# A change to a kernel

A Trainium2 kernel in Tile. Each change is traced through the code before it is run; then its result is given, and at the end why.

## The inputs

From the reference program:

~~~python
D_MODEL = 1024
BATCH = 1
SEQ = 128
DEPTH = 2
DEC_BATCH = 1
DEC_SEQ = 256
PAST_LEN = 128
GRID_W = 64
NA_HEADS = 8
NA_DH = 64
NA_ROWS = 8
NA_COLS = 16
NA_QCOL_BLOCK = 16
NA_KCOL_BLOCK = 32
DIFF_HEADS = 4
DIFF_DH = 64
RET_HEADS = 8
RET_DH = 64
RET_CHUNK = 128
LRU_WIDTH = 512
LRU_BLOCKS = 8
LRU_CONV = 4
LRU_C = 8.0
N_BRANCH = 4
BRANCH_W = 512
D_FF = 4 * D_MODEL
ROPE_BASE = 10000.0
QUERY_BLOCK = 128
EPS = 1e-6
NEG_INF = -1e30
NA_W = NA_HEADS * NA_DH
DIFF_QK_W = 2 * DIFF_HEADS * DIFF_DH
DIFF_V_W = DIFF_HEADS * 2 * DIFF_DH
RET_W = RET_HEADS * RET_DH
IN_WIDTHS = (NA_W, NA_W, NA_W, DIFF_QK_W, DIFF_QK_W, DIFF_V_W, RET_W, RET_W, RET_W, RET_W, LRU_WIDTH, LRU_WIDTH, N_BRANCH * D_MODEL)
IN_WIDTH = sum(IN_WIDTHS)
kernel_name = "hybrid_flow_backbone_ctx_prefix_step"
~~~

The reference program's inputs, by name, type and shape:

~~~text
x_prompt: float32 [1, 128, 1024]
x_sample: float32 [1, 256, 1024]
cache_na_k: float32 [1, 2, 8, 128, 64]
cache_na_v: float32 [1, 2, 8, 128, 64]
cache_diff_k: float32 [1, 2, 2, 4, 128, 64]
cache_diff_v: float32 [1, 2, 4, 128, 128]
state_ret_fwd: float32 [1, 2, 8, 64, 64]
state_ret_bwd: float32 [1, 2, 8, 64, 64]
state_lru_fwd: float32 [1, 2, 512]
state_lru_bwd: float32 [1, 2, 512]
c: float32 [1, 1024]
c_ctx: float32 [1024]
ada_w: float32 [2, 1024, 6144]
ada_b: float32 [2, 6144]
norm_mix_pre: float32 [2, 1024]
norm_mix_post: float32 [2, 1024]
norm_ffn_pre: float32 [2, 1024]
norm_ffn_post: float32 [2, 1024]
w_in: float32 [2, 1024, 10240]
na_rpb: float32 [2, 8, 15, 31]
diff_lq1: float32 [2, 64]
diff_lk1: float32 [2, 64]
diff_lq2: float32 [2, 64]
diff_lk2: float32 [2, 64]
diff_norm: float32 [2, 128]
ret_theta_fwd: float32 [2, 8]
ret_theta_bwd: float32 [2, 8]
ret_norm: float32 [2, 512]
lru_conv_w: float32 [2, 4, 512]
lru_conv_b: float32 [2, 512]
lru_wa_fwd: float32 [2, 8, 64, 64]
lru_ba_fwd: float32 [2, 512]
lru_wx_fwd: float32 [2, 8, 64, 64]
lru_bx_fwd: float32 [2, 512]
lru_lam_fwd: float32 [2, 512]
lru_wa_bwd: float32 [2, 8, 64, 64]
lru_ba_bwd: float32 [2, 512]
lru_wx_bwd: float32 [2, 8, 64, 64]
lru_bx_bwd: float32 [2, 512]
lru_lam_bwd: float32 [2, 512]
w_branch: float32 [2, 4, 512, 1024]
w_out: float32 [2, 1024, 1024]
mlp_w1: float32 [2, 1024, 4096]
mlp_w2: float32 [2, 4096, 1024]
~~~

## The kernel

This version passes the check below. Parts that the changes do not touch are left out, as marked.

~~~python
import math
from contextlib import ExitStack
import numpy as np
import concourse.bass as bass
import concourse.tile as tile
from concourse import mybir
from concourse._compat import with_exitstack
F32 = mybir.dt.float32
F32R = mybir.dt.float32r
AF = mybir.ActivationFunctionType
ALU = mybir.AluOpType
PSUM = bass.MemoryType.PSUM
DRAM = bass.MemoryType.DRAM
DEPTH = 2
D = 1024
KT = D // 128
NTOK = 384
EPS = 1e-6
GELU_C = math.sqrt(2.0 / math.pi)
C_ID, C_ROT, C_MASK, C_COS, C_SIN, C_REL, C_IO, C_ZF, C_ZB, C_END = (
    0, 128, 256, 320, 576, 832, 1216, 1472, 1473, 1474)
R_MIX, R_FFN, R_CB, R_CW, R_BAF, R_BXF, R_LF, R_BAB, R_BXB, R_LB, R_SF, R_SB, R_RN, R_DN, R_END = (
# ... lines 23 to 49 left out
class Clock:
    HOP = 0.08
    def __init__(self):
        self.eng = dict(PE=0.0, ACT=0.0, DVE=0.0, POOL=0.0, SP=0.0, DMA=0.0)
        self.ready, self.used, self.slots = {}, {}, {}
    def alloc(self, t, tag, bufs):
        live = self.slots.setdefault(tag, [])
        free = 0.0
        if len(live) >= bufs:
            old = min(live, key=lambda n: self.used[n])
            live.remove(old)
            free = self.used[old]
        live.append(t.name)
        self.ready[t.name] = self.used[t.name] = free
        return t
    def at(self, needs):
        return max((x if isinstance(x, float) else self.ready.get(x.name, 0.0) + self.HOP for x in needs), default=0.0)
    def free(self, tag, bufs, n):
        u = sorted(self.used[x] for x in self.slots.get(tag, []))
        u = [0.0] * (bufs - len(u)) + u
        return u[n - 1]
    def note(self, eng, cost, outs, ins, dma=0.0):
        s = self.eng[eng]
        for a in ins:
# ... lines 74 to 77 left out
        self.eng[eng] = e
# ... lines 79 to 86 left out
def _size(a):
    n = 1
    for s in a.shape[1:]:
        n *= s
    return n
class Engine:
    def __init__(self, clock, raw, key):
        self.clock, self.raw, self.key = clock, raw, key
    def __getattr__(self, name):
        f = getattr(self.raw, name)
        def call(*a, **k):
            r = f(*a, **k)
            aps = [x for x in (*a, *k.values()) if hasattr(x, "space")]
            outs = [aps[0]]
            if "accum_out" in k:
                outs.append(k["accum_out"])
            if name == "tensor_tensor_reduce":
                outs.append(aps[-1])
            self.clock.note(self.key, self.cost(name, aps, k), outs, aps[1:], self.moved(name, aps))
            return r
        return call
    def moved(self, name, aps):
        if name != "dma_start":
            return 0.0
        return _size(aps[0]) * aps[0].shape[0] * 4 / 330e3
    def cost(self, name, aps, k):
# ... lines 113 to 133 left out
        return 0.07 + n / 960
def run(gen):
    for _ in gen:
        pass
@with_exitstack
def hybrid_flow_kernel(ctx: ExitStack, tc: tile.TileContext, I, O):
    nc = tc.nc
    cp = ctx.enter_context(tc.tile_pool(name="cp", bufs=1))
    wp = ctx.enter_context(tc.tile_pool(name="wp", bufs=1))
    sp = ctx.enter_context(tc.tile_pool(name="sp", bufs=1))
    ps = ctx.enter_context(tc.tile_pool(name="ps", bufs=1, space=PSUM))
    dp = ctx.enter_context(tc.tile_pool(name="dp", bufs=1, space=DRAM))
    ctx.enter_context(tc.manual_schedule())
    clock = Clock()
    ACT, DVE, POOL = (Engine(clock, e, k) for e, k in ((nc.scalar, "ACT"), (nc.vector, "DVE"), (nc.gpsimd, "POOL")))
    PE, SP = Engine(clock, nc.tensor, "PE"), Engine(clock, nc.sync, "SP")
    act, dve, pool, mm = ACT.activation, DVE, POOL, PE.matmul
    BUFS = {"raw": 2, "wh": 3, "wl": 3}
    def wtile(shape, dt, tag):
        return clock.alloc(wp.tile(shape, dt, tag=tag, name=tag, bufs=BUFS[tag]), tag, BUFS[tag])
    def stile(shape, tag, bufs, dt=F32):
        return clock.alloc(sp.tile(shape, dt, tag=tag, name=tag, bufs=bufs), tag, bufs)
    def ctile(tag):
        return stile([128, 392], tag, 4)
    def tmp():
        return stile([128, 392], "tmp", 9)
    def half():
        return stile([128, 512], "half", 4)
    def big():
        return stile([128, 1024], "big", 4)
    def small(n, tag="small", bufs=24):
        return stile([128, n], tag, bufs)
    NB = dict(y=6, mm=2)
    def bank(tag="y"):
        return clock.alloc(ps.tile([128, 512], F32, tag=tag, name=tag, bufs=NB[tag]), tag, NB[tag])
    cst = cp.tile([128, C_END], F32, name="cst")
# ... lines 170 to 175 left out
    def transpose(out, in_, n=128):
        PE.transpose(out, in_, ident[0:n, 0:n])
    condT = cp.tile([128, KT, 32], F32, name="condT")
# ... lines 179 to 186 left out
    mhalf = cp.tile([128, 8], F32, name="mhalf")
    pool.memset(mhalf, -0.5)
    def rstd_(ss, n, width):
        v = small(n)
        dve.tensor_scalar(v, ss, 1.0 / width, EPS, op0=ALU.mult, op1=ALU.add)
        r = small(n)
        pool.tensor_tensor(r, v, mhalf[:, 0:n], op=ALU.pow)
        return r
    def x_src(l, t):
        if l == 0:
            return I["x_prompt"][0] if t == 0 else I["x_sample"][0, (t - 1) * 128:t * 128]
        return xscr[t * 128:(t + 1) * 128]
    xscr = dp.tile([NTOK, D], F32, name="xscr")
    def load_x(l):
        xs = []
        for t in range(3):
            x = big()
            SP.dma_start(x, x_src(l, t))
            xs.append(x)
        return xs
# ... lines 207 to 221 left out
    def turn_rows(r, pp):
        p = bank()
        transpose(p[:, 0:R_END], r, R_END)
        act(pp, p[:, 0:R_END], AF.Copy)
    def stage_params():
# ... lines 227 to 276 left out
        lp = cp.tile([128, 48], F32, name="lp")
# ... lines 278 to 289 left out
        for l in range(DEPTH):
            pp = pps[l]
            li = 0.8 - 0.6 * math.exp(-0.3 * l)
            nlam = cp.tile([128, 1], F32, name=f"nlam{l}")
            dve.tensor_sub(nlam, e2[:, 2 * l + 1:2 * l + 2], e2[:, 2 * l:2 * l + 1])
            dve.tensor_scalar(nlam, nlam, -li, None, op0=ALU.add)
            hb = cp.tile([128, 24], F32, name=f"hb{l}")
            dve.tensor_scalar(hb, pp[:, R_BAF:R_BAF + 24], 0.5, None, op0=ALU.mult)
            dn = cp.tile([128, 1], F32, name=f"dn{l}")
            dve.tensor_scalar(dn, pp[:, R_DN:R_DN + 1], 1.0 - li, None, op0=ALU.mult)
            rn = cp.tile([128, 4], F32, name=f"rn{l}")
            dve.tensor_scalar(rn, pp[:, R_RN:R_RN + 4], 0.5, None, op0=ALU.mult)
            lg = lp[:, 16 * l:16 * l + 16].rearrange("p (d h) -> p d h", d=2)
            lgc = cp.tile([128, 2, 4], F32, name=f"lgc{l}")
            dve.tensor_copy(lgc[0:64], lg[0:64, :, 0::2])
            dve.tensor_copy(lgc[64:128], lg[64:128, :, 1::2])
            nlb = cp.tile([128, 8], F32, name=f"nlb{l}")
            dve.tensor_scalar(nlb, lg[:, 1], -1.0, None, op0=ALU.mult)
            zt = cp.tile([128, 8, 2], F32, name=f"zt{l}")
            for d, col in enumerate((C_ZF, C_ZB)):
                dve.tensor_scalar(zt[:, :, d], lg[:, d], cst[:, col:col + 1], None, op0=ALU.mult)
            act(zt, zt, AF.Exp)
            LP[l].update(nlam=nlam, hb=hb, dn=dn, rn=rn, lg=lg, nlb=nlb, lgc=lgc, zt=zt,
                         kl=lp[:, 32 + 8 * l:40 + 8 * l].rearrange("p (d j) -> p d j", d=2))
            yield
    loads = []
    state = dict(load=0, split=0, held=0)
    LA = 2
    queue, active, stream = [], [], []
    LIMIT = (8, 4)
    BACKLOG = 2.0
    def add_load(src, view, pieces):
        ld = dict(src=src, view=view, pieces=[], raw=None, left=len(pieces))
        for sl, dims, fn, pre in pieces:
            ld["pieces"].append(dict(load=ld, sl=sl, dims=dims, fn=fn, pre=pre, op=None, whole=False, home=None))
        loads.append(ld)
    def issue_loads(n):
        while state["load"] < min(n, len(loads)):
            i = state["load"]
            if i >= BUFS["raw"] and loads[i - BUFS["raw"]]["left"]:
                break
            ld = loads[i]
            raw = wtile([128, 2048], F32, "raw")
            ld["raw"] = ld["view"](raw)
            SP.dma_start(ld["raw"], ld["src"])
            state["load"] += 1
    def split(hi, lo, s):
        t, n = clock.eng, _size(s)
        if t["DVE"] + n / 1920 + n / 960 < t["ACT"] + n / 1200:
            dve.tensor_copy(hi, s)
        else:
            act(hi, s, AF.Copy)
        dve.tensor_sub(lo, s, hi)
    def half_of(v, n):
        if isinstance(v, list):
            return v[n]
        return v[:, n] if len(v.shape) == 3 else v[:, n * 512:(n + 1) * 512]
    def home_bia():
        b = [stile([128, 640], "bia", 4, F32R)[:, 0:512] for _ in range(4)]
        return b[0:2], b[2:4]
    def home_sbd():
        return [[b[:, 0:512], b[:, 512:1024]] for b in (stile([128, 1024], "sbd", 1, F32R), stile([128, 1024], "big", 4, F32R))]
    def ahead(i):
        n = LA
        while i + 1 < len(stream) and (n or stream[i + 1]["home"]):
            i += 1
            n -= stream[i]["home"] is None
        return i
    def prepare(i):
        while state["split"] <= min(i, len(stream) - 1):
            p = stream[state["split"]]
            ld = p["load"]
            if ld["raw"] is None:
                issue_loads(state["load"] + 1)
                if ld["raw"] is None:
                    break
            if p["sl"] is None:
                p["op"] = (ld["raw"],)
            else:
                s = p["sl"](ld["raw"])
                if p["home"]:
                    hi, lo = p["home"]()
                    for n in range(2):
                        split(hi[n], lo[n], half_of(s, n))
                else:
                    hi = p["dims"](wtile([128, 1024], F32R, "wh"))
                    lo = p["dims"](wtile([128, 1024], F32R, "wl"))
                    split(hi, lo, s)
                p["op"] = (hi, lo)
                ld["left"] -= 1
            state["split"] += 1
        issue_loads(len(loads))
    def later(gen, tag, cap=(0, 0)):
        task = dict(gen=gen, tag=tag, cap=cap, need=())
        if cap == (0, 0):
            active.append(task)
        else:
            queue.append(task)
    def advance(task):
        r = next(task["gen"], "end")
        if r == "end":
            active.remove(task)
        else:
            task["need"] = r or ()
    def admit():
        while queue and all(sum(t["cap"][i] for t in active) + queue[0]["cap"][i] <= LIMIT[i] for i in range(2)):
            active.append(queue.pop(0))
    def poll():
        admit()
        for task in list(active):
            now = clock.eng["PE"]
            if max(clock.eng["DVE"], clock.eng["ACT"]) > now + BACKLOG or clock.free("y", 6, 2) > now or state["held"] > 4:
                return
            need = task["need"]
            if need() if callable(need) else clock.at(need) <= now:
                advance(task)
    def drain_side(tag):
        while any(t["tag"] == tag for t in queue + active):
            admit()
            for task in list(active):
                if not callable(task["need"]) or task["need"]():
                    advance(task)
    def run_stream():
        stream.extend(p for ld in loads for p in ld["pieces"])
        i = 0
        while i < len(stream):
            p = stream[i]
            prepare(ahead(i))
            if p["pre"]:
                p["pre"]()
            poll()
            if p["whole"]:
# ... lines 422 to 430 left out
            i += n
    def greedy(gens):
        todo = [[g, next(g)] for g in gens]
        while todo:
            c = min(todo, key=lambda c: clock.at(c[1]))
            r = next(c[0], "end")
            if r == "end":
                todo.remove(c)
            else:
                c[1] = r
    def hl_tiles():
        return (stile([128, KT, NTOK], "hh", 1, F32R), stile([128, KT, NTOK], "hl", 1, F32R))
    def halves(v):
        return v[:, 0:512], v[:, 512:1024]
    def sum_squares(parts):
        ss = small(2)
        for n in range(2):
            act(half(), parts[n], AF.Square, accum_out=ss[:, n:n + 1])
        return ss
    def rstd_row(ss):
        v, r = small(1), small(1)
        dve.tensor_add(v, ss[:, 0:1], ss[:, 1:2])
        dve.tensor_scalar(v, v, 1.0 / D, EPS, op0=ALU.mult, op1=ALU.add)
        pool.tensor_tensor(r, v, mhalf[:, 0:1], op=ALU.pow)
        return r
    def post_norm(x, t, y, G):
        yield y
        ss = sum_squares(y)
        yield (ss,)
        r = rstd_row(ss)
        q = min(t, 1)
        xs = halves(x)
        yield (r,)
        d = half()
        dve.scalar_tensor_tensor(d, y[0], r, G[q][0], op0=ALU.mult, op1=ALU.mult)
        dve.tensor_add(xs[0], xs[0], d)
        yield (r,)
        d = half()
        dve.scalar_tensor_tensor(d, y[1], r, G[q][1], op0=ALU.mult, op1=ALU.mult)
        dve.tensor_add(xs[1], xs[1], d)
# ... lines 471 to 484 left out
    def pre_norm_b(t, H, AB, ps_):
        q = min(t, 1)
        hh, hl = H
        dst = slice(t * 128, (t + 1) * 128)
        for n in range(2):
            p = ps_[n]
            yield (p,)
            A, B = AB
            hf = half()
            on_act = clock.eng["ACT"] < clock.eng["DVE"]
            for j in range(4):
                k = n * 4 + j
                s = slice(j * 128, (j + 1) * 128)
                if on_act:
                    act(hf[:, s], p[:, s], AF.Identity, scale=A[:, k, q:q + 1], bias=B[:, k, q:q + 1])
                else:
                    dve.tensor_scalar(hf[:, s], p[:, s], A[:, k, q:q + 1], B[:, k, q:q + 1], op0=ALU.mult, op1=ALU.add)
            hv = hf.rearrange("p (j c) -> p j c", j=4)
            yield (hf,)
            split(hh[:, n * 4:n * 4 + 4, dst], hl[:, n * 4:n * 4 + 4, dst], hv)
    def pre_norm(x, t, H, AB, tag):
        out = []
        yield from pre_norm_a(x, tag, out)
        yield from pre_norm_b(t, H, AB, out)
    def add_ada(l, g, done, now):
        st = {}
        def start():
            br, pr = half(), half() if g else None
            dve.memset(br, 0.0)
            if g:
                dve.memset(pr, 1.0)
            for q in range(2):
                ACT.dma_start(br[q::32], I["ada_b"][l, g * 2048:(g + 1) * 2048].rearrange("(g c) -> g c", g=4))
                if g:
                    gain = I["norm_mix_post" if g == 1 else "norm_ffn_post"][l].rearrange("(g c) -> g c", g=2)
                    r0 = 0 if g == 1 else 64
                    ACT.dma_start(pr[r0 + q:r0 + q + 33:32], gain)
            st["br"], st["pr"] = br, pr
        def piece(k):
            def fn(raw):
                yield
                if k == 0:
                    state["held"] += 1
                    st["acc"] = bank()
                if k == (0 if now else KT - 3):
                    start()
                for c in range(4):
                    mm(st["acc"][32 * c:32 * c + 32], condT[:, k], raw[:, c * 512:(c + 1) * 512],
                       start=k == 0, stop=k == KT - 1, tile_position=(0, 32 * c))
                if k == KT - 1:
                    R = stile([128, 512], "R", 2) if g else half()
                    dve.tensor_add(R, st["acc"], st["br"])
                    state["held"] -= 1
                    if g:
                        dve.tensor_mul(R, R, st["pr"])
                    def finish():
                        yield (R,)
                        p = bank()
                        for j in range(4):
                            transpose(p[:, j * 128:(j + 1) * 128], R[:, j * 128:(j + 1) * 128])
                        mod = stile([128, 4, 4, 2], "mod", 4)
                        pv = p.rearrange("p (j g q) -> p g j q", j=4, g=4)
                        for c in range(4):
                            dve.tensor_copy(mod[:, c], pv[:, c, :, 0:2])
                        done(R, mod)
                    if now:
                        run(finish())
                    else:
                        later(finish(), "ada")
            return fn
# ... lines 555 to 557 left out
    def scale_cols(mod, c0, pp, row):
        A = stile([128, KT, 2], "A", 2)
        sc = mod[:, c0:c0 + 2].rearrange("p g j q -> p (g j) q")
        for q in range(2):
            dve.scalar_tensor_tensor(A[:, :, q], sc[:, :, q], 1.0, pp[:, row:row + 8], op0=ALU.add, op1=ALU.mult)
        return A
    def gain_tiles(R, r0):
        G = []
        for q in range(2):
            g = []
            for n in range(2):
                t = stile([128, 512], "v", 6)
                s = R[r0 + 32 * n + q:r0 + 32 * n + q + 1, :]
                SP.dma_start(t, bass.AP(tensor=s.tensor, offset=s.offset, ap=[list(s.ap[0]), [0, 128], [1, 512]]))
                g.append(t)
            G.append(g)
        return G
    def triple(p, pairs):
        n = len(pairs)
        for i, (ah, al, bh, bl) in enumerate(pairs):
            mm(p, ah, bh, start=i == 0, stop=False)
            mm(p, ah, bl, start=False, stop=False)
            mm(p, al, bh, start=False, stop=i == n - 1)
            if i % 2:
                yield
    def add_proj_cm(l, c0, n, H, evac, pre=None):
        def piece(i):
            def fn(hi, lo):
                p = bank("mm")[:, 0:NTOK]
                hh, hl = H()
                yield from triple(p, [(hi[:, k], lo[:, k], hh[:, k], hl[:, k]) for k in range(KT)])
                evac(i, p)
            return fn
        for i in range(0, n, 2):
            src = I["w_in"][l][:, c0 + i * 128:c0 + i * 128 + 256].rearrange("(k p) c -> p k c", p=128)
            add_load(src, lambda raw: raw.rearrange("p (k c) -> p k c", k=KT),
                     [((lambda v, s=s: v[:, :, s * 128:(s + 1) * 128]),
                       (lambda t: t.rearrange("p (k c) -> p k c", k=KT)),
                       piece(i + s), pre if i + s == 0 else None) for s in range(2)])
    def add_proj_tm(l, c0, H, evac, first=False):
        st = {}
        def part(kq, t, hi, lo):
            hh, hl = H()
            if kq == 0:
                st[t] = bank()
                state["held"] += 1
            tk = slice(t * 128, (t + 1) * 128)
            p = st[t]
            for kk in range(2):
                k = kq * 2 + kk
                wh, wl = half_of(hi, kk), half_of(lo, kk)
                mm(p, hh[:, k, tk], wh, start=k == 0, stop=False)
                mm(p, hl[:, k, tk], wh, start=False, stop=False)
                mm(p, hh[:, k, tk], wl, start=False, stop=k == KT - 1)
            if kq == 3:
                evac(t, p)
                state["held"] -= 1
        def piece(kq):
            def fn(hi, lo):
                for t in range(3):
                    part(kq, t, hi, lo)
                    yield
            return fn
        for khalf in range(2):
            src = I["w_in"][l][khalf * 512:(khalf + 1) * 512, c0:c0 + 512].rearrange("(k p) c -> p k c", p=128)
            add_load(src, lambda raw: raw.rearrange("p (k c) -> p k c", k=4),
                     [((lambda v, s=s: v[:, 2 * s:2 * s + 2]), (lambda t: t.rearrange("p (k c) -> p k c", k=2)),
                       piece(khalf * 2 + s), None) for s in range(2)])
        loads[-1]["pieces"][1]["home"] = home_bia if first else None
        return part
    def add_layer(l):
        S = {}
        P = lambda k: LP[l][k]
        def vtile():
            return stile([128, 512], "v", 6)
        def heads(v, n):
            return v.rearrange("p (h d) -> p h d", h=n)
        def v_evac(name, out=None, n=8):
            S[name] = [None] * 3
            def ev(t, p):
                v = vtile()
                act(v, p, AF.Copy)
                S[name][t] = v
                if t == 0 and out is not None:
                    ACT.dma_start(out.rearrange("h t d -> t h d"), heads(v, n))
            return ev
        def load_ctx(kname, vname, comps):
            kr = half()
            if comps:
                ACT.dma_start(kr.rearrange("p (c h d) -> p c h d", c=2, h=4)[:, 0], I[kname][0, l, 0].rearrange("h t d -> t h d"))
                ACT.dma_start(kr.rearrange("p (c h d) -> p c h d", c=2, h=4)[:, 1], I[kname][0, l, 1].rearrange("h t d -> t h d"))
                vh = 4
            else:
                ACT.dma_start(heads(kr, 8), I[kname][0, l].rearrange("h t d -> t h d"))
                vh = 8
            vc = stile([128, 512], "vctx", 1)
            ACT.dma_start(heads(vc, vh), I[vname][0, l].rearrange("h t d -> t h d"))
            return kr, vc
        def ctx_task(key, kname, vname, comps):
            kr, vc = load_ctx(kname, vname, comps)
            yield (kr,)
            p = bank()
            for j in range(4):
                transpose(p[:, j * 128:(j + 1) * 128], kr[:, j * 128:(j + 1) * 128])
            kc = stile([128, 4, 128], "kctx", 1)
            act(kc, p.rearrange("p (j c) -> p j c", j=4), AF.Copy)
            S[key] = kc, vc
        def key_out(tiles, outs):
            yield tiles
            p = bank()
            for j in range(4):
                transpose(p[:, j * 128:(j + 1) * 128], tiles[j][:, 0:128])
            ko = half()
            act(ko, p, AF.Copy)
            n = 8 // len(outs)
            for i, o in enumerate(outs):
                ACT.dma_start(o, heads(ko[:, i * (512 // len(outs)):(i + 1) * (512 // len(outs))], n))
        def softmax_exp(sc, W):
            nm = small(1)
            dve.tensor_reduce(nm, sc, mybir.AxisListType.X, ALU.max, negate=True)
            e = tmp()[:, 0:W]
            sm = small(1)
            act(e, sc, AF.Exp, bias=nm, accum_out=sm)
            return e, sm
        def inverse(sm):
            r = small(1)
            dve.reciprocal(r, sm)
            return r
        S["dq"], S["dk"] = [None] * 4, [None] * 4
        def rope(x):
            p = bank()[:, 0:256]
            mm(p, rot, x[:, 128:384], start=True, stop=True)
            a = tmp()[:, 0:256]
            pool.tensor_tensor(a, x[:, 128:384], cst[:, C_COS:C_COS + 256], op=ALU.mult)
            b = tmp()[:, 0:256]
            dve.tensor_mul(b, p, cst[:, C_SIN:C_SIN + 256])
            dve.tensor_add(x[:, 128:384], a, b)
        def rope_task(x):
            yield (x,)
            rope(x)
        def dq_evac(i, p):
            t = ctile("setA_q")
            act(t[:, 0:NTOK], p, AF.Copy, scale=0.125)
            S["dq"][i] = t
            if i == 0:
                lru_load()
                later(ctx_task("dctx", "cache_diff_k", "cache_diff_v", True), "yB")
            later(rope_task(t), "yB")
        def dk_evac(i, p):
            t = ctile("setA_k")
            act(t[:, 0:NTOK], p, AF.Copy)
            S["dk"][i] = t
            later(rope_task(t), "yB")
            if i == 3:
                later(key_out(S["dk"], [O["df_k"][0, l, c].rearrange("h t d -> t h d") for c in range(2)]), "yB")
                for h in range(4):
                    later(diff_head(h), "yB", (4, 1))
                later(S["split_yB"](), "yB")
# ... lines 716 to 723 left out
            def combine(er):
                (e0, s0), (e1, s1) = er
                yield (s0, s1)
                r0, r1 = inverse(s0), inverse(s1)
                r1l = small(1)
                dve.tensor_mul(r1l, r1, P("nlam"))
                dve.tensor_scalar(e0, e0, r0, None, op0=ALU.mult)
                dve.scalar_tensor_tensor(e0, e1, r1l, e0, op0=ALU.mult, op1=ALU.add)
                return e0
            def sample(t):
                er = []
                for c in range(2):
                    s = bank()[:, 0:384]
                    lq = q[c][rs, 128 + 128 * t:256 + 128 * t]
                    mm(s[:, 0:256], lq, k[c][rs, 128:384], start=True, stop=True)
                    mm(s[:, 256:384], lq, S["dctx"][0][rs, js[c]], start=True, stop=True)
                    er.append(softmax_exp(s, 384))
                return (yield from combine(er))
            def put(a, t):
                p = bank()
                for b in range(3):
                    transpose(p[:, b * 128:(b + 1) * 128], a[:, b * 128:(b + 1) * 128])
                act(atv[:, :, t], p[:, 0:384].rearrange("p (b c) -> p b c", b=3), AF.Copy)
# ... lines 747 to 800 left out
        NL = 386
        def atile():
            return stile([128, 392], "acc", 8)
# ... lines 804 to 810 left out
            xd = ctile("setB_x")
# ... lines 812 to 816 left out
        def gelu(a, gv):
            yield (a,)
            dve.tensor_scalar(a, a, 0.044715, 1.0, op0=ALU.mult, op1=ALU.add)
            dve.tensor_mul(a, a, gv)
            yield (a,)
            act(a, a, AF.Tanh, scale=GELU_C)
            yield (a,)
            dve.scalar_tensor_tensor(gv, a, 1.0, gv, op0=ALU.add, op1=ALU.mult)
        def lg_evac(j, p):
            g = ctile("setB_g")
            gv = g[:, 0:NTOK]
            act(gv, p, AF.Copy)
            a = atile()[:, 0:NTOK]
            act(a, p, AF.Square)
            S["gg"][j] = g
            later(gelu(a, gv), "yB")
            later(lru_tile(j), "yD", (7, 0))
            if j == 3:
                later(S["split_yD"](), "yD")
        def lru_w(m):
            return S["bia"][m][:, 128:384].rearrange("p (j e) -> p j e", j=4)
        def lru_load():
            S["bia"] = [stile([128, 640], "bia", 4) for _ in range(4)]
            for b in S["bia"]:
                pool.memset(b[:, 0:128], 0.0)
                pool.memset(b[:, 512:640], 0.0)
            for m, n in enumerate(("lru_wa_fwd", "lru_wx_fwd", "lru_wa_bwd", "lru_wx_bwd")):
                ACT.dma_start(lru_w(m), I[n][l].rearrange("(j q) d e -> (q d) j e", q=2))
# ... lines 845 to 924 left out
        def rq_evac(j, p):
            if j == 0:
                later(ctx_task("nctx", "cache_na_k", "cache_na_v", False), "yA")
            t = ctile("setA_q")
            act(t[:, 0:NTOK], p, AF.Copy)
            S["rq"][j] = t
        def rk_evac(j, p):
            t = ctile("setA_k")
            act(t[:, 0:NTOK], p, AF.Copy, scale=0.125)
            S["rk"][j] = t
            later(ret_pair(j), "yC", (6, 2))
            if j == 3:
                later(S["split_yC"](), "yC")
# ... lines 938 to 1022 left out
        def backward(t):
            return t[:, 128:384].rearrange("p (r c) -> p r c", r=4)[:, :, ::-1]
        def nq_evac(i, p):
            t = ctile("setB_x")
            act(t[:, 0:128], p[:, 0:128], AF.Copy, scale=0.125)
            act(backward(t), p[:, 128:384].rearrange("p (r c) -> p r c", r=4), AF.Copy, scale=0.125)
            S["nq"][i] = t
            if i == 0:
                na_bias(0)
                na_bias(1)
        def nk_evac(i, p):
            t = ctile("setB_g")
            act(t[:, 0:NTOK], p, AF.Copy)
            S["nk"][i] = t
            later(na_pair(i), "yA", (6, 2))
            if i == 3:
                later(key_out(S["nk"], [O["na_k"][0, l].rearrange("h t d -> t h d")]), "yA")
                later(S["split_yA"](), "yA")
        def na_bias(j):
            rpb = I["na_rpb"]
            for hh in range(2):
                b = S["bia"][2 * (j % 2) + hh][:, 128:512]
                for par in range(2):
                    off = rpb.offset + ((l * 8 + 2 * j + hh) * 15 + 5 - par) * 31 - 48
                    ACT.dma_start(b[64 * par:64 * par + 64].rearrange("p (j c) -> p j c", j=6),
                                        bass.AP(tensor=rpb.tensor, offset=off, ap=[[1, 64], [31, 6], [1, 64]]))
# ... lines 1049 to 1075 left out
            def scaled(es):
                yield [s for _, s in es]
                for z, sm in es:
                    dve.tensor_scalar(z, z, inverse(sm), None, op0=ALU.mult)
                return [z for z, _ in es]
            def put(es, t):
                order = (0, 1, 2) if t == 0 else (2, 0, 1)
                for hh in range(2):
                    p = bank()
                    for c in range(3):
                        transpose(p[:, order[c] * 128:(order[c] + 1) * 128], es[hh][:, c * 128:(c + 1) * 128])
                    act(ptv[hh][:, :, t], p[:, 0:384].rearrange("p (b c) -> p b c", b=3), AF.Copy)
# ... lines 1088 to 1127 left out
        acc, th = {}, {}
        def gate_evac(i, p):
            t = stile([128, NTOK], "th", 4)
            act(t, p, AF.Tanh, scale=0.5)
            th[i] = t
        def split_m(d):
            mh, ml = S["M"]
            act(mh[:, d], acc[d], AF.Copy, scale=0.5)
            dve.scalar_tensor_tensor(ml[:, d], acc[d], 0.5, mh[:, d], op0=ALU.mult, op1=ALU.subtract)
        def add_gate_branch(bi, ykey, first, last):
            Y = {}
            def split_y(j):
                yh, yl = stile([128, NTOK], "yh", 4, F32R), stile([128, NTOK], "yl", 4, F32R)
                split(yh, yl, S[ykey][j])
                Y["h"].append(yh)
                Y["l"].append(yl)
            def split_task():
                Y["h"], Y["l"] = [], []
                yield lambda: S["yfree"]
                S["yfree"] = False
                for j in range(4):
                    yield lambda: S[ykey][j] is not None
                    split_y(j)
            def need_y():
                drain_side(ykey)
            def piece(dd):
                def fn(hi, lo):
                    for s in range(2):
                        d = 2 * dd + s
                        p = bank("mm")[:, 0:NTOK]
                        c = slice(s * 128, (s + 1) * 128)
                        yield from triple(p, [(hi[:, k, c], lo[:, k, c], Y["h"][k], Y["l"][k]) for k in range(4)])
                        if first:
                            acc[d] = atile()[:, 0:NTOK]
                            dve.scalar_tensor_tensor(acc[d], th[d], 1.0, p, op0=ALU.add, op1=ALU.mult)
                        else:
                            t = th[d]
                            dve.scalar_tensor_tensor(t, t, 1.0, p, op0=ALU.add, op1=ALU.mult)
                            (dve if last else pool).tensor_tensor(acc[d], acc[d], t, op=ALU.add)
                    if dd == 3:
                        S["yfree"] = True
                    if last and dd == 2:
                        S["M"] = hl_tiles()
                    if last and dd >= 2:
                        for d in range(4) if dd == 2 else range(4, 8):
                            split_m(d)
                return fn
# ... lines 1175 to 1181 left out
            S["split_" + ykey] = split_task
        def out_mm(k, t, hi, lo):
            mh, ml = S["M"]
            tk = slice(t * 128, (t + 1) * 128)
            for n in range(2):
                p, wh, wl = S["y"][t][n], half_of(hi, n), half_of(lo, n)
                mm(p, mh[:, k, tk], wh, start=k == 0, stop=False)
                mm(p, ml[:, k, tk], wh, start=False, stop=False)
                mm(p, mh[:, k, tk], wl, start=False, stop=k == KT - 1)
        def add_out():
            def piece(k):
                def fn(hi, lo):
                    if k == 0:
                        S["y"] = [[bank() for _ in range(2)] for _ in range(3)]
                    for t in range(3):
                        out_mm(k, t, hi, lo)
                        yield
                return fn
            def first():
                S["X"] = load_x(l)
                S["G"] = gain_tiles(G[(l, 1)][0], 0)
                S["A2"] = scale_cols(G[(l, 2)][1], 0, pps[l], R_FFN)
                S["B2"] = G[(l, 1)][1][:, 2:4].rearrange("p g j q -> p (g j) q")
            for k in range(0, KT, 2):
                src = I["w_out"][l][k * 128:(k + 2) * 128].rearrange("(k p) c -> p k c", p=128)
                add_load(src, lambda raw: raw.rearrange("p (k c) -> p k c", k=2),
                         [((lambda v, s=s: v[:, s]), (lambda t: t), piece(k + s), first if k + s == 0 else None)
                          for s in range(2)])
            tail = loads[-2]["pieces"][0]
            tail["home"], loads[-2]["pieces"][1]["home"] = home_bia, home_sbd
            tail["whole"], tail["fn"] = True, out_tail
        def out_tail(i):
            prepare(i + 4)
            ops = [stream[i + s]["op"] for s in range(4)]
            for t in range(3):
                for s in range(4):
                    out_mm(KT - 4 + s, t, *ops[s])
            S["H2"] = S["M"]
            up_p = [bank("mm") for _ in range(2)]
            end = clock.eng["PE"]
            def ups(tk):
                for s in range(2):
                    run(up_mm(up_p[s], tk, *stream[i + 4 + s]["op"]))
            def rows_(t):
                yield from post_norm(S["X"][t], t, S["y"][t], S["G"])
                yield from pre_norm(S["X"][t], t, S["H2"], (S["A2"], S["B2"]), "y")
                yield (S["H2"][1],)
                if t == 0:
                    ups(slice(0, 128))
            def more():
                yield (end,)
                prepare(i + 5)
            greedy([rows_(0), more(), rows_(1), rows_(2)])
            ups(slice(128, 384))
            for s in range(2):
                up_evac(s, up_p[s])
            S["G2"] = gain_tiles(G[(l, 2)][0], 64)
            S["z"] = [[bank() for _ in range(2)] for _ in range(3)]
            return 6
        s_ = {}
        def up_mm(p, tk, hi, lo):
            hh, hl = S["H2"]
            yield from triple(p[:, tk], [(hi[:, k], lo[:, k], hh[:, k, tk], hl[:, k, tk]) for k in range(KT)])
        def up_evac(f, p):
            p = p[:, 0:NTOK]
            r = tmp()[:, 0:NTOK]
            act(r, p, AF.Relu)
            dve.tensor_mul(r, r, p)
            sh = stile([128, NTOK], "yh", 4, F32R)
            sl = stile([128, NTOK], "yl", 4, F32R)
            act(sh, r, AF.Copy)
            dve.tensor_sub(sl, r, sh)
            s_[f] = (sh, sl)
        def down_mm(f, t, hi, lo):
            sh, sl = s_[f]
            tk = slice(t * 128, (t + 1) * 128)
            for n in range(2):
                p, wh, wl = S["z"][t][n], half_of(hi, n), half_of(lo, n)
                mm(p, sh[:, tk], wh, start=f == 0, stop=False)
                mm(p, sl[:, tk], wh, start=False, stop=False)
                mm(p, sh[:, tk], wl, start=False, stop=f == 31)
        def add_mlp():
            def up(f):
                def fn(hi, lo):
                    p = bank("mm")
                    yield from up_mm(p, slice(0, NTOK), hi, lo)
                    up_evac(f, p)
                return fn
            def down(f):
                def fn(hi, lo):
                    for t in range(3):
                        down_mm(f, t, hi, lo)
                        yield
                return fn
            def w1(f):
                src = I["mlp_w1"][l][:, f * 128:f * 128 + 256].rearrange("(k p) c -> p k c", p=128)
                add_load(src, lambda raw: raw.rearrange("p (k c) -> p k c", k=KT),
                         [((lambda v, s=s: v[:, :, s * 128:(s + 1) * 128]),
                           (lambda t: t.rearrange("p (k c) -> p k c", k=KT)), up(f + s), None) for s in range(2)])
            def w2(f):
                src = I["mlp_w2"][l][f * 128:f * 128 + 256].rearrange("(k p) c -> p k c", p=128)
                add_load(src, lambda raw: raw.rearrange("p (k c) -> p k c", k=2),
                         [((lambda v, s=s: v[:, s]), (lambda t: t), down(f + s), None) for s in range(2)])
            for f in range(0, 28, 2):
                w1(f)
                w2(f)
            for f in (28, 30):
                w1(f)
            for f in (28, 30):
                w2(f)
            tail = loads[-2]["pieces"][0]
            tail["home"], loads[-2]["pieces"][1]["home"] = home_bia, home_sbd
            tail["whole"], tail["fn"] = True, mlp_tail
        def mlp_tail(i):
            prepare(i + 4)
            ops = [stream[i + s]["op"] for s in range(4) if i + s < len(stream)]
            for t in range(3):
                for s in range(4):
                    down_mm(28 + s, t, *ops[s])
            nxt = layers[l + 1] if l + 1 < DEPTH else None
            if nxt is None:
                def out(t):
                    yield from post_norm(S["X"][t], t, S["z"][t], S["G2"])
                    dst = O["y_p"][0] if t == 0 else O["y_s"][0, (t - 1) * 128:t * 128]
                    SP.dma_start(dst, S["X"][t])
                greedy([out(t) for t in range(3)])
                return 4
            H = nxt["S"]["H"] = hl_tiles()
            nxt["S"]["hst"] = stile([128, 8], "hst", 2)
            A, B = mix_cols(l + 1)
            end = clock.eng["PE"]
            def rows_(t):
                yield from post_norm(S["X"][t], t, S["z"][t], S["G2"])
                SP.dma_start(xscr[t * 128:(t + 1) * 128], S["X"][t])
                yield from pre_norm(S["X"][t], t, H, (A, B), "mm")
                yield (H[1],)
                for kq in range(4):
                    nxt["first"](kq, t, *stream[i + 4 + kq]["op"])
            def more():
                yield (end,)
                prepare(i + 5)
                yield (end + 1.2,)
                prepare(i + 7)
            greedy([rows_(0), more(), rows_(1), rows_(2)])
            return 8
        def H():
            return S["H"]
        col = lambda b: b * 512
        first = add_proj_tm(l, col(5), H, v_evac("dv", O["df_v"][0, l], 4), True)
        add_proj_cm(l, col(3), 4, H, dq_evac)
        add_proj_cm(l, col(4), 4, H, dk_evac)
        add_proj_cm(l, col(10), 4, H, lx_evac)
        add_proj_cm(l, col(11), 4, H, lg_evac)
        add_proj_cm(l, col(9), 4, H, rg_evac)
        add_proj_tm(l, col(8), H, v_evac("rv"))
        add_gate_branch(1, "yB", True, False)
        add_proj_cm(l, col(6), 4, H, rq_evac)
        add_proj_cm(l, col(7), 4, H, rk_evac)
        add_gate_branch(3, "yD", False, False)
        add_proj_tm(l, col(2), H, v_evac("nv", O["na_v"][0, l], 8))
        add_proj_cm(l, col(0), 4, H, nq_evac)
        add_proj_cm(l, col(1), 4, H, nk_evac)
        add_gate_branch(2, "yC", False, False)
        add_gate_branch(0, "yA", False, True)
        add_out()
        n_mixer = len(loads)
        add_mlp()
        return dict(S=S, first=first, n_mixer=n_mixer)
    G = {}
    layers = []
    row0 = stage_rows(0)
    pps = [cp.tile([128, R_END], F32, name=f"pp{l}") for l in range(DEPTH)]
    LP = [dict(pp=pp) for pp in pps]
    def mix_cols(l):
        mod = G[(l, 0)][1]
        return scale_cols(mod, 2, pps[l], R_MIX), mod[:, 0:2].rearrange("p g j q -> p (g j) q")
    def ada(l, g, now=False):
        def done(R, mod):
            G[(l, g)] = (R, mod)
        add_ada(l, g, done, now)
    def take(f, *a):
        n = len(loads)
        r = f(*a)
        out = loads[n:]
        del loads[n:]
        return r, out
    ada(0, 0, True)
    start_at = len(loads)
    for l in range(DEPTH):
        ad = []
# ... lines 1372 to 1374 left out
        lay, body = take(add_layer, l)
        lay["n_mixer"] -= len(loads)
        layers.append(lay)
        for i, ld in enumerate(body):
            loads.append(ld)
            if 4 <= i < lay["n_mixer"] - 6 and ad:
                loads.append(ad.pop(0))
        assert not ad
    issue_loads(2)
    X = load_x(0)
    S0 = layers[0]["S"]
    S0["H"] = hl_tiles()
    S0["hst"] = stile([128, 8], "hst", 2)
    AB = []
    turned = [[], [], []]
    def early_norm():
        greedy([pre_norm_a(X[t], "mm" if t == 2 else "y", turned[t]) for t in range(3)])
    loads[7]["pieces"][0]["pre"] = early_norm
    def start(i):
        SP.dma_start(cst[:, 128:C_END], I["const"][:, 128:C_END])
        turn_rows(row0, pps[0])
        AB.extend(mix_cols(0))
        def rows_(t):
            yield from pre_norm_b(t, S0["H"], AB, turned[t])
            yield (S0["H"][1],)
            for kq in range(4):
                layers[0]["first"](kq, t, *stream[i + kq]["op"])
        greedy([rows_(t) for t in range(3)])
        later(stage_params(), "yB")
        return 4
    p0 = loads[start_at]["pieces"][0]
    p0["whole"], p0["fn"] = True, start
    run_stream()
_INS = ['x_prompt', 'x_sample', 'cache_na_k', 'cache_na_v', 'cache_diff_k', 'cache_diff_v', 'state_ret_fwd',
        'state_ret_bwd', 'state_lru_fwd', 'state_lru_bwd', 'c', 'c_ctx', 'ada_w', 'ada_b', 'norm_mix_pre',
        'norm_mix_post', 'norm_ffn_pre', 'norm_ffn_post', 'w_in', 'na_rpb', 'diff_lq1', 'diff_lk1', 'diff_lq2',
        'diff_lk2', 'diff_norm', 'ret_theta_fwd', 'ret_theta_bwd', 'ret_norm', 'lru_conv_w', 'lru_conv_b',
        'lru_wa_fwd', 'lru_ba_fwd', 'lru_wx_fwd', 'lru_bx_fwd', 'lru_lam_fwd', 'lru_wa_bwd', 'lru_ba_bwd',
        'lru_wx_bwd', 'lru_bx_bwd', 'lru_lam_bwd', 'w_branch', 'w_out', 'mlp_w1', 'mlp_w2']
_OUTS = [('y_p', (1, 128, 1024)), ('y_s', (1, 256, 1024)),
# ... lines 1415 to 1418 left out
def kernel(**inputs):
    import concourse.bacc as _bacc
    from concourse.bass_utils import run_bass_kernel_spmd as _run
    nc = _bacc.Bacc("TRN2", target_bir_lowering=False, num_devices=1)
    arrays, ins, outs = {}, {}, {}
    for name in _INS + ["const"]:
        a = shape_constants() if name == "const" else np.ascontiguousarray(inputs[name])
        arrays[f"in_{name}"] = a
        ins[name] = nc.dram_tensor(f"in_{name}", a.shape, mybir.dt.from_np(a.dtype), kind="ExternalInput").ap()
    for name, shape in _OUTS:
        outs[name] = nc.dram_tensor(f"out_{name}", shape, F32, kind="ExternalOutput").ap()
# ... lines 1430 to 1434 left out
~~~

## The check

Each version is built for the chip and then run in the instruction-level simulator with its race detector on. The run must end, and the outputs must be finite and agree with the reference within bounds. A version can fail by a data race, a semaphore race, a deadlock, NaN or inf, wrong values, a read of memory that it has not written, or a refusal by the build. The simulator fills memory that was never written with NaN and refuses most reads of bytes that still belong to an earlier tile. Tile gives a tile its slot at its first write; tiles of one tag take their slots in the order in which the code first writes them, while other ready work may be reordered; a deadlock over slots is found when the kernel is built. The race detector takes semaphore waits and drains, with what follows from them, as order. Queue order serves between TensorE's matmuls and transposes, except in the row-tile case below; on another engine it does not order a compute instruction's write after an earlier compute instruction's read, whatever the distance. It also counts as data races, when nothing orders them, two engines on one PSUM bank and 32-partition quadrant, reads included; two matmuls from different row tiles of one tiling mode into one bank and quadrant; and two Pool instructions in which different Q7 cores both read or both write the same 16 partitions, the cores being counted from each operand's start partition. A wait on an engine's compute instruction covers its earlier compute instructions. Most reads of SBUF or PSUM bytes last written under another tensor's name are refused, padding included.

## Change 1, to the kernel above

~~~diff
--- before.py
+++ after.py
@@ -321,7 +321,7 @@
     def add_load(src, view, pieces):
         ld = dict(src=src, view=view, pieces=[], raw=None, left=len(pieces))
         for sl, dims, fn, pre in pieces:
-            ld["pieces"].append(dict(load=ld, sl=sl, dims=dims, fn=fn, pre=pre, op=None, whole=False, home=None))
+            ld["pieces"].append(dict(load=ld, sl=sl, dims=dims, fn=fn, pre=pre, op=None, whole=False, home=None, late=False))
         loads.append(ld)
     def issue_loads(n):
         while state["load"] < min(n, len(loads)):
@@ -349,9 +349,18 @@
         return b[0:2], b[2:4]
     def home_sbd():
         return [[b[:, 0:512], b[:, 512:1024]] for b in (stile([128, 1024], "sbd", 1, F32R), stile([128, 1024], "big", 4, F32R))]
+    def home_256(tags):
+        def home():
+            return [[stile([128, 392], t, n, F32R)[:, 0:256] for _ in range(4)] for t, n in tags]
+        return home
+    HOMES = [None, home_256((("setA_q", 4), ("setA_k", 4))), home_256((("setB_x", 4), ("setB_g", 4))),
+             home_256((("acc", 8), ("acc", 8)))]
+    def mark_first(pieces):
+        for i, pc in enumerate(pieces):
+            pc["home"], pc["late"] = HOMES[i], i > 0
     def ahead(i):
         n = LA
-        while i + 1 < len(stream) and (n or stream[i + 1]["home"]):
+        while i + 1 < len(stream) and not stream[i + 1]["late"] and (n or stream[i + 1]["home"]):
             i += 1
             n -= stream[i]["home"] is None
         return i
@@ -369,7 +378,7 @@
                 s = p["sl"](ld["raw"])
                 if p["home"]:
                     hi, lo = p["home"]()
-                    for n in range(2):
+                    for n in range(len(hi)):
                         split(hi[n], lo[n], half_of(s, n))
                 else:
                     hi = p["dims"](wtile([128, 1024], F32R, "wh"))
@@ -379,6 +388,12 @@
                 ld["left"] -= 1
             state["split"] += 1
         issue_loads(len(loads))
+    def prepare_steps(i, n, at):
+        for j in range(i, n):
+            ld = stream[j]["load"]
+            issue_loads(len(loads))
+            yield (ld["raw"],) if stream[j]["home"] else (ld["raw"], at)
+            prepare(j)
     def later(gen, tag, cap=(0, 0)):
         task = dict(gen=gen, tag=tag, cap=cap, need=())
         if cap == (0, 0):
@@ -596,21 +611,22 @@
                        piece(i + s), pre if i + s == 0 else None) for s in range(2)])
     def add_proj_tm(l, c0, H, evac, first=False):
         st = {}
-        def part(kq, t, hi, lo):
+        def part(i, t, hi, lo):
             hh, hl = H()
-            if kq == 0:
+            if i == 0:
                 st[t] = bank()
                 state["held"] += 1
             tk = slice(t * 128, (t + 1) * 128)
-            p = st[t]
-            for kk in range(2):
-                k = kq * 2 + kk
+            p = st[t][:, (i % 2) * 256:(i % 2) * 256 + 256] if first else st[t]
+            n, k0 = (4, (i // 2) * 4) if first else (2, i * 2)
+            for kk in range(n):
+                k = k0 + kk
                 wh, wl = half_of(hi, kk), half_of(lo, kk)
                 mm(p, hh[:, k, tk], wh, start=k == 0, stop=False)
                 mm(p, hl[:, k, tk], wh, start=False, stop=False)
                 mm(p, hh[:, k, tk], wl, start=False, stop=k == KT - 1)
-            if kq == 3:
-                evac(t, p)
+            if i == 3:
+                evac(t, st[t])
                 state["held"] -= 1
         def piece(kq):
             def fn(hi, lo):
@@ -620,10 +636,16 @@
             return fn
         for khalf in range(2):
             src = I["w_in"][l][khalf * 512:(khalf + 1) * 512, c0:c0 + 512].rearrange("(k p) c -> p k c", p=128)
+            if first:
+                cut = [((lambda v, s=s: v[:, :, s * 256:(s + 1) * 256]), (lambda t: t.rearrange("p (k c) -> p k c", k=4)))
+                       for s in range(2)]
+            else:
+                cut = [((lambda v, s=s: v[:, 2 * s:2 * s + 2]), (lambda t: t.rearrange("p (k c) -> p k c", k=2)))
+                       for s in range(2)]
             add_load(src, lambda raw: raw.rearrange("p (k c) -> p k c", k=4),
-                     [((lambda v, s=s: v[:, 2 * s:2 * s + 2]), (lambda t: t.rearrange("p (k c) -> p k c", k=2)),
-                       piece(khalf * 2 + s), None) for s in range(2)])
-        loads[-1]["pieces"][1]["home"] = home_bia if first else None
+                     [(*cut[s], piece(khalf * 2 + s), None) for s in range(2)])
+        if first:
+            mark_first(loads[-2]["pieces"] + loads[-1]["pieces"])
         return part
     def add_layer(l):
         S = {}
@@ -1217,27 +1239,46 @@
                 for s in range(4):
                     out_mm(KT - 4 + s, t, *ops[s])
             S["H2"] = S["M"]
-            up_p = [bank("mm") for _ in range(2)]
             end = clock.eng["PE"]
-            def ups(tk):
-                for s in range(2):
-                    run(up_mm(up_p[s], tk, *stream[i + 4 + s]["op"]))
+            for f in range(4):
+                s_[f] = (stile([128, NTOK], "yh", 4, F32R), stile([128, NTOK], "yl", 4, F32R))
             def rows_(t):
                 yield from post_norm(S["X"][t], t, S["y"][t], S["G"])
                 yield from pre_norm(S["X"][t], t, S["H2"], (S["A2"], S["B2"]), "y")
                 yield (S["H2"][1],)
-                if t == 0:
-                    ups(slice(0, 128))
-            def more():
-                yield (end,)
-                prepare(i + 5)
-            greedy([rows_(0), more(), rows_(1), rows_(2)])
-            ups(slice(128, 384))
-            for s in range(2):
-                up_evac(s, up_p[s])
+                hh, hl = S["H2"]
+                tk = slice(t * 128, (t + 1) * 128)
+                p = bank("mm")
+                for s in range(4):
+                    while stream[i + 4 + s]["op"] is None:
+                        yield (clock.eng["PE"] + 0.5,)
+                    hi, lo = stream[i + 4 + s]["op"]
+                    c = slice((s // 2) * 256, (s // 2) * 256 + 256)
+                    for kk in range(4):
+                        k = (s % 2) * 4 + kk
+                        wh, wl = half_of(hi, kk), half_of(lo, kk)
+                        mm(p[:, c], hh[:, k, tk], wh, start=k == 0, stop=False)
+                        mm(p[:, c], hl[:, k, tk], wh, start=False, stop=False)
+                        mm(p[:, c], hh[:, k, tk], wl, start=False, stop=k == KT - 1)
+                    yield (clock.eng["PE"],)
+                yield (p,)
+                r = half()
+                act(r, p, AF.Relu)
+                dve.tensor_mul(r, r, p)
+                yield (r,)
+                p = bank()
+                for f in range(4):
+                    transpose(p[:, f * 128:(f + 1) * 128], r[:, f * 128:(f + 1) * 128])
+                for f in range(4):
+                    yield (p,)
+                    sh, sl = s_[f]
+                    q = p[:, f * 128:(f + 1) * 128]
+                    act(sh[:, tk], q, AF.Copy)
+                    dve.tensor_sub(sl[:, tk], q, sh[:, tk])
+            greedy([rows_(0), prepare_steps(i + 5, i + 11, end), rows_(1), rows_(2)])
             S["G2"] = gain_tiles(G[(l, 2)][0], 64)
             S["z"] = [[bank() for _ in range(2)] for _ in range(3)]
-            return 6
+            return 8
         s_ = {}
         def up_mm(p, tk, hi, lo):
             hh, hl = S["H2"]
@@ -1282,7 +1323,17 @@
                 src = I["mlp_w2"][l][f * 128:f * 128 + 256].rearrange("(k p) c -> p k c", p=128)
                 add_load(src, lambda raw: raw.rearrange("p (k c) -> p k c", k=2),
                          [((lambda v, s=s: v[:, s]), (lambda t: t), down(f + s), None) for s in range(2)])
-            for f in range(0, 28, 2):
+            n = len(loads)
+            for f in (0, 2):
+                w1(f)
+            mark_first(loads[n]["pieces"] + loads[n + 1]["pieces"])
+            for ld in loads[n:]:
+                for s, pc in enumerate(ld["pieces"]):
+                    pc["sl"] = lambda v, s=s: v[:, 4 * s:4 * s + 4]
+                    pc["dims"] = lambda t: t.rearrange("p (k c) -> p k c", k=4)
+            for f in (0, 2):
+                w2(f)
+            for f in range(4, 28, 2):
                 w1(f)
                 w2(f)
             for f in (28, 30):
@@ -1315,14 +1366,12 @@
                 SP.dma_start(xscr[t * 128:(t + 1) * 128], S["X"][t])
                 yield from pre_norm(S["X"][t], t, H, (A, B), "mm")
                 yield (H[1],)
-                for kq in range(4):
-                    nxt["first"](kq, t, *stream[i + 4 + kq]["op"])
-            def more():
-                yield (end,)
-                prepare(i + 5)
-                yield (end + 1.2,)
-                prepare(i + 7)
-            greedy([rows_(0), more(), rows_(1), rows_(2)])
+                for s in range(4):
+                    while stream[i + 4 + s]["op"] is None:
+                        yield (clock.eng["PE"] + 0.5,)
+                    nxt["first"](s, t, *stream[i + 4 + s]["op"])
+                    yield (clock.eng["PE"],)
+            greedy([rows_(0), prepare_steps(i + 5, i + 10, end), rows_(1), rows_(2)])
             return 8
         def H():
             return S["H"]
@@ -1397,9 +1446,12 @@
         def rows_(t):
             yield from pre_norm_b(t, S0["H"], AB, turned[t])
             yield (S0["H"][1],)
-            for kq in range(4):
-                layers[0]["first"](kq, t, *stream[i + kq]["op"])
-        greedy([rows_(t) for t in range(3)])
+            for s in range(4):
+                while stream[i + s]["op"] is None:
+                    yield (clock.eng["PE"] + 0.5,)
+                layers[0]["first"](s, t, *stream[i + s]["op"])
+                yield (clock.eng["PE"],)
+        greedy([rows_(0), prepare_steps(i, i + 6, 0.0), rows_(1), rows_(2)])
         later(stage_params(), "yB")
         return 4
     p0 = loads[start_at]["pieces"][0]
~~~

### Trace

1. Hunks in order.
 - `add_load`: new key `late`.
 - `home_256`, `HOMES`, `mark_first`: four hi and four lo tiles [128,392] F32R, cut to 256 columns, in tags `setA_q`/`setA_k`, `setB_x`/`setB_g`, and `acc` twice.
 - `ahead`: stops before a late piece.
 - `prepare`: loops over `len(hi)`.
 - `prepare_steps`: new generator.
 - `add_proj_tm`/`part`: with `first`, weights are cut by column half and k half, and the PSUM target is half of bank `st[t]`.
 - `out_tail`: token-major up projection in a `mm` bank, Relu, square, transposes into a `y` bank, split into `yh`/`yl`; returns 8.
 - `add_mlp`: loads w1(0), w1(2), w2(0), w2(2) first, with the w1 pieces cut by k half.
 - `mlp_tail`, `start`: rows wait for `op` and interleave with `prepare_steps`.

2. Home tiles. Each split writes 256 columns of a 392-column F32 or F32R tile, both 4 bytes wide, so slot sizes do not change. For a cut `v[:, :, s*256:(s+1)*256]` of shape [128,4,256], `half_of(s, n)` has three dims and returns `v[:, n]`, [128,256]. This matches `hi[n]`. Piece 3 takes eight `acc` tiles with `bufs=8`, four hi and four lo, which is exactly full. Nothing out of bounds here.

3. Unhomed piece 0. `dims` gives the `wh` tile as "p (k c) -> p k c" with k=4, hence [128,4,256], and 4·256 = 1024. `half_of(hi, kk)` is `v[:, kk]`, 256 columns. The shapes agree with the 256-column PSUM slice.

4. Is the k and column mapping of `part` right? Piece index is `khalf*2+s`. i=0: columns 0:256, k 0..3. i=1: columns 256:512, k 0..3. i=2: columns 0:256, k 4..7. i=3: columns 256:512, k 4..7. `k0 = (i // 2) * 4` and `(i % 2) * 256` agree with the cuts, and `evac` runs after i=3. The mapping is right.

5. Are the written-bits right for that order? All of `st[t]` is one tile [128,512] F32, 2048 bytes, one bank. The output covers 128 partitions, so all four quadrants. Take t=0 in `start`.
 - i=0: k=0 has `start=True` on columns 0:256; bits are set there; k=1..3 accumulate. Columns 0:256 hold the sum over k 0..3.
 - i=1: k=0 again has `start=k == 0` true, now on columns 256:512. The Trainium skill's page "PSUM — Partial Sum Buffer" states that a first matmul clears the bits of the whole 2 KiB bank on the quadrants written, not merely those of its own columns. Bits of columns 0:256 become clear; their data stays.
 - i=2: k=4, `start=False`, columns 0:256. The bits are clear, so the first matmul `hh·wh` overwrites the partial sum and sets the bits. Later ones add to k 4..7 only.
 - i=3: columns 256:512 still have their bits set by i=1, and i=2 started nothing, so they accumulate correctly.
 Result: columns 0:256 of `dv` lose the contribution of k 0..3, half of the contraction.

6. Could another order save it? Each row runs `for s in range(4)` in order, and TensorE completes matmuls in program order. The three rows use separate banks. The same order occurs in `mlp_tail` through `nxt["first"](s, t, ...)`. No line starts the second column group only after the first is closed. The lost half is therefore independent of schedule. `v_evac("dv", O["df_v"][0, l], 4)` copies the bank and, for t=0, sends it to output `df_v`, so on a chip an output would hold finite wrong values directly.

7. Does the new up projection share the fault? There `c = slice((s // 2) * 256, ...)` and `k = (s % 2) * 4 + kk`. s=0,1 finish columns 0:256 over k 0..7; only then does s=2 start columns 256:512. The clear at s=2 touches a closed group whose data stays readable. This is sound.

8. Up results. w1(0) carries columns 0..255 as two k halves, w1(2) columns 256..511. Relu and square give `r` [128 tokens, 512]. Four transposes put f·128 blocks into `p`, then `sh[:, tk]` and `sl[:, tk]` are written for each t. After three rows all 384 columns of the four `yh`/`yl` pairs are written before `down` reads. Relu writes `half()` from PSUM, and `tensor_mul(r, r, p)` has one PSUM input, which is legal. The `sub` writes F32R in SBUF. No unwritten read.

9. Slots of `wh`/`wl` (three each). In `start`: piece i, then i+4, i+5: three. In `mlp_tail`: i+4, i+8, i+9: three. In `out_tail`: i+4, then `prepare_steps(i + 5, i + 11, end)` reaches i+8, i+9, i+10: four. Piece i+4 is read at s=0 by `rows_(2)`, so i+10 needs that slot back first.

10. Is that a deadlock? The generator may yield for i+10 at about `end`, before `rows_(2)` reaches its s=0 matmuls. If its split is emitted first on ACT and DVE, and those queues keep that order, `rows_(2)` norm work sits behind it while the split waits for those matmuls: a cycle. Two things stay open: the modelled time of the raw load (`note` and `cost` are partly left out), and whether the builder may move the other ready work ahead of the blocked split. `rows_(2)` does not need i+10, so such reordering dissolves the cycle. This is a real risk, not a certainty.

11. Waits in `rows_`. `while stream[...]["op"] is None` yields PE time + 0.5. `prepare_steps` has a finite need in the same `greedy`. The raw buffers refill because each `left` reaches 0 after two splits. The Python loop has no evident livelock, though the left-out clock lines bear on it.

12. Weighing. The bank-wide clear at i=1 in `part` loses half of the contraction for 256 of the 512 `dv` columns on every schedule, in both layers. The four-deep use of three `wh` slots in `out_tail` could stop the build earlier, but depends on emission time and on the scheduler. The forecast is finite wrong values, with a slot deadlock as the main alternative.

Verdict before the run: it gives wrong values (chance of passing: 3 in 100).

### Result

The version deadlocked.

~~~text
DeadlockException: Deadlock detected!
Tile wh_5762 (needed by I-5764, InstActivation from kernel.py::98) is waiting for a slot of tag 'wh' (without tag= or offset=, a tile's tag is its name) of pool 'wp' (bufs=3); all of that tag's slots are held by wh_5560, wh_5752, wh_5756.
Tile raw_6103 (needed by I-6104, InstDMACopy from kernel.py::98) is waiting for a slot of tag 'raw' (without tag= or offset=, a tile's tag is its name) of pool 'wp' (bufs=2); all of that tag's slots are held by raw_5694, raw_5760.
If the tiles on a line above must be live at the same time, raise bufs= for their tag or give some of them another tag.
  line 1482, in kernel: with tile.TileContext(nc) as tc:
~~~

## Trying a fix

Steps 9 and 10 found it: wh_5560 is piece i+4, wh_5752 and wh_5756 are i+8 and i+9, and wh_5762 is i+10; raw_6103 waits behind them. The range must stop at i+9. Step 5's lost partial sum also needs column-first pieces, as in step 7.

~~~diff
--- before.py
+++ after.py
@@ -618,6 +618,6 @@
                 state["held"] += 1
             tk = slice(t * 128, (t + 1) * 128)
-            p = st[t][:, (i % 2) * 256:(i % 2) * 256 + 256] if first else st[t]
-            n, k0 = (4, (i // 2) * 4) if first else (2, i * 2)
+            p = st[t][:, (i // 2) * 256:(i // 2) * 256 + 256] if first else st[t]
+            n, k0 = (4, (i % 2) * 4) if first else (2, i * 2)
             for kk in range(n):
                 k = k0 + kk
@@ -638,10 +638,12 @@
             src = I["w_in"][l][khalf * 512:(khalf + 1) * 512, c0:c0 + 512].rearrange("(k p) c -> p k c", p=128)
             if first:
-                cut = [((lambda v, s=s: v[:, :, s * 256:(s + 1) * 256]), (lambda t: t.rearrange("p (k c) -> p k c", k=4)))
+                cc = c0 + khalf * 256
+                src = I["w_in"][l][:, cc:cc + 256].rearrange("(k p) c -> p k c", p=128)
+                cut = [((lambda v, s=s: v[:, 4 * s:4 * s + 4]), (lambda t: t.rearrange("p (k c) -> p k c", k=4)))
                        for s in range(2)]
             else:
                 cut = [((lambda v, s=s: v[:, 2 * s:2 * s + 2]), (lambda t: t.rearrange("p (k c) -> p k c", k=2)))
                        for s in range(2)]
-            add_load(src, lambda raw: raw.rearrange("p (k c) -> p k c", k=4),
+            add_load(src, lambda raw, n=KT if first else 4: raw.rearrange("p (k c) -> p k c", k=n),
                      [(*cut[s], piece(khalf * 2 + s), None) for s in range(2)])
         if first:
@@ -1276,5 +1278,5 @@
                     act(sh[:, tk], q, AF.Copy)
                     dve.tensor_sub(sl[:, tk], q, sh[:, tk])
-            greedy([rows_(0), prepare_steps(i + 5, i + 11, end), rows_(1), rows_(2)])
+            greedy([rows_(0), prepare_steps(i + 5, i + 10, end), rows_(1), rows_(2)])
             S["G2"] = gain_tiles(G[(l, 2)][0], 64)
             S["z"] = [[bank() for _ in range(2)] for _ in range(3)]
~~~

Inside the tail only i+4, i+8 and i+9 now use wh and wl; i+10 is split after every row has read i+4. Each dv column group closes before the next start clears the bank's bits, and each load stays 2048 columns wide. The remaining risk is a hidden slot cycle: three rows share two mm banks and four half slots, with part of the clock model and pre_norm_a unprinted. A pass is likelier than not. Chance of passing: 77 in 100.

The patched version passed the check.

The run confirms that the deadlock is gone and nothing behind it fails; the patched version was not run on a chip. No run tested the column hunks alone or showed wrong values. "only i+4, i+8 and i+9" is false: the `wh` tiles of i+2 and i+3 are read in the tail first. "needs column-first pieces" is too strong: one `start` on the bank's first matmul and one `stop` on its last would serve. The patch cures the fault, giving up the early split of i+10.

## Why change 1 failed

The message and the stated slot rule decide: a first write waits for a free slot of its tag. `tc.manual_schedule()` is in force, and the build did not reorder its way out. The message names the holders and the waiting write, not the unfinished reads. That reads of i+4 in a row stood behind the blocked split is inferred from the code, with part of the clock model left out.

Before the change, `more()` called only `prepare(i + 5)`, so two unhomed up pieces, i+4 and i+5, were live beside the rows, on `BUFS` of three.

On a chip. The build stops while the instructions are being ordered, so no program exists and nothing reaches a chip.

The trace in hindsight. Step 10 went wrong in its weight. It derived this very cycle, then called it "a real risk, not a certainty", leaving open the modelled time of the raw load and whether the builder might move the norm work ahead. It never weighed `ctx.enter_context(tc.manual_schedule())`. `Clock.alloc` also shows why the model is blind: it takes a slot's free time from accesses noted so far, so it cannot count `rows_(2)`'s unissued matmuls. Nor does the need of `prepare_steps` name the slot. Step 9's own count, four against three, set beside three in `start` and `mlp_tail`, marked `i + 11` as the odd one out.

Step 12 ranked wrong values first, although a build deadlock comes before any value exists.

Steps 5 and 6 stand by the PSUM page.

To carry over. When a change splits weights ahead between rows that still read an earlier piece, count the live tiles of the tag up to the last row's reads. If the count exceeds `bufs` and, with the engine's order fixed by `tc.manual_schedule()`, the readers' inputs can be emitted behind the waiting split on its engine, rank a build deadlock above any value fault.
